# A change to a kernel

A Trainium2 kernel in raw Bass. Each change is traced through the code before it is run; then its result is given, and at the end why.

## The inputs

From the reference program:

~~~python
D_MODEL = 1024
BATCH = 1
SEQ = 512
DEPTH = 2
DEC_BATCH = 8
DEC_SEQ = 1
PAST_LEN = 4096
PAGE_SIZE = 128
R_HEADS = 4
R_DK = 128
R_DV = 128
G_HEADS = 4
G_EXP = 128
G_DV = 128
M_INNER = 2 * D_MODEL
M_HEADS = 4
M_DH = M_INNER // M_HEADS
M_CONV = 4
QKV_BLOCK = 4
D_FF = 2816
CHUNK = 64
EPS = 1e-6
ROPE_BASE = 10000.0
N_EVEN = (DEPTH + 1) // 2
N_ODD = DEPTH // 2
EVEN_IN = 2 * R_HEADS * (R_DK + R_DV) + 2 * G_HEADS * (G_EXP + G_DV)
EVEN_OUT = R_HEADS * R_DV + G_HEADS * G_DV
kernel_name = 'hybrid_retention_hgrn2_mlstm_macaron_step'
~~~

The reference program's inputs, by name, type and shape:

~~~text
x_prompt: float32 [1, 512, 1024]
x_sample: float32 [8, 1, 1024]
state_ret: float32 [8, 1, 4, 128, 128]
state_hgrn: float32 [8, 1, 4, 128, 128]
state_mlstm_C: float32 [8, 1, 4, 512, 512]
state_mlstm_n: float32 [8, 1, 4, 512]
state_mlstm_m: float32 [8, 1, 4]
state_mlstm_conv: float32 [8, 1, 3, 2048]
norm_g: float32 [2, 3, 1024]
final_norm_g: float32 [1024]
ffn_w_gate: float32 [2, 2, 1024, 2816]
ffn_w_up: float32 [2, 2, 1024, 2816]
ffn_w_down: float32 [2, 2, 2816, 1024]
ev_w_in: float32 [1, 1024, 4096]
ev_w_out: float32 [1, 1024, 1024]
ret_norm_g: float32 [1, 4, 128]
hg_norm_g: float32 [1, 4, 128]
hg_lb_logits: float32 [3, 512]
ml_w_in: float32 [1, 1024, 4096]
ml_conv_w: float32 [1, 4, 2048]
ml_conv_b: float32 [1, 2048]
ml_w_q: float32 [1, 512, 4, 4]
ml_w_k: float32 [1, 512, 4, 4]
ml_w_v: float32 [1, 512, 4, 4]
ml_w_ig: float32 [1, 6144, 4]
ml_b_ig: float32 [1, 4]
ml_w_fg: float32 [1, 6144, 4]
ml_b_fg: float32 [1, 4]
ml_norm_g: float32 [1, 4, 512]
ml_skip: float32 [1, 2048]
ml_w_down: float32 [1, 2048, 1024]
~~~

## The kernel

This version passes the check below. Parts that the changes do not touch are left out, as marked.

~~~python
import math
from contextlib import ExitStack
import numpy as np
import concourse.bass as bass
from concourse import mybir
F32 = mybir.dt.float32
F32R = mybir.dt.float32r
U32 = mybir.dt.uint32
ALU = mybir.AluOpType
ACT = mybir.ActivationFunctionType
AX = mybir.AxisListType
P = 128
DM = 1024
KD = DM // P
TP = 512
# ... lines 16 to 18 left out
NC = TP // P
# ... lines 20 to 22 left out
NH = 4
# ... lines 24 to 74 left out
def hybrid_trunk(nc, a, o):
    ctx = ExitStack()
    with ctx:
# ... lines 78 to 87 left out
        def S(name):
            name = CARRY[name][0] if name in CARRY else name
            if name not in sems:
                sems[name] = ctx.enter_context(nc.semaphore("s_" + name))
            return sems[name]
# ... lines 93 to 148 left out
        st_out = place("st_out", [P, NH, P])
# ... lines 150 to 161 left out
        r_vtok, r_etok = (v_tok[:, :, :], lev[0][:, :].rearrange("p (c v) -> p c v", c=NC)), (e_tok[:, :, :], lev[1][:, :].rearrange("p (c v) -> p c v", c=NC))
# ... lines 163 to 244 left out
        ps = ctx.enter_context(nc.psum_tensor("ps", [P, 8, 512], F32))
# ... lines 246 to 432 left out
        def _(pool):
# ... lines 434 to 441 left out
            def state_out(r, h):
                pool.wait_ge(S("st_out"), NH * (1 - r) + h + 1)
                pool.dma_start(o[("ret_p", "hgrn_p")[r]][0, 0, h], st_out[:, h, :]).then_inc(S("st_p_sent"), 16)
# ... lines 445 to 565 left out
        def _(act):
# ... lines 567 to 677 left out
            def hgrn(h, k):
                if h < NH:
                    if k == 0:
                        act.wait_ge(S("g_b"), 2 * h + 2)
                        if h:
                            act.wait_ge(S("st_out"), h)
                        nc.scalar.activation(e_bt, e_b[:, P - 1:TP:P], ACT.Exp)
                        nc.scalar.activation(e_y[:, :], e_y[:, :], ACT.Exp).then_inc(S("g_x"), 1)
                    if k == 1:
                        act.wait_ge(S("g_tr"), h + 1)
                        nc.scalar.activation(v_tok[:, :, :], ps[:, 4, :].rearrange("p (c v) -> p c v", c=NC), ACT.Copy)
                        nc.scalar.activation(e_tok[:, :, :], ps[:, 5, :].rearrange("p (c v) -> p c v", c=NC), ACT.Copy).then_inc(S("g_vt"), 1)
                        level_exp(h, 0)
                        level_exp(h, 1)
                if k == 1 and h:
                    attended(h - 1)
                if h < NH:
                    if k == 1:
                        nc.scalar.activation(e_x[:, :], e_b, ACT.Exp).then_inc(S("g_x"), 1)
                    if k >= 2:
                        level_exp(h, 2 * k - 2)
                    if k in (2, 3):
                        level_exp(h, 2 * k - 1)
                    if k == 4 and h:
                        hgrn_root(h - 1)
            def sample_values(r):
                act.wait_ge(S("es_v"), 2 - r)
                if r == 0:
                    act.wait_ge(S("e_sent"), 16)
                nc.scalar.activation(v8e[:, :], ps[0:NS, 6, :], ACT.Copy).then_inc(S("es_ve"), 1)
                act.wait_ge(S("es_ve"), 2 - r)
                act.dma_start(e_scr[r], v8e[:, :]).then_inc(S("e_sent"), 16)
            for u in range(32):
                hi(u0 + u + 1, (u + 1) % 4, KD)
                if u == 0:
                    norm_root(1, by_rstd_e)
                if u >= 2 and u != 9:
                    shape(u - 2)
                if u == 8:
                    shape(7)
                    for h in range(NH):
                        act.wait_ge(S("g_k"), h + 1)
                        nc.scalar.activation(gf[:, h, :], gf[:, h, :], ACT.Ln, scale=lbv[:, 4, h:h + 1], bias=lbv[:, 3, h:h + 1])\
                            .then_inc(S("g_f"), 1)
                if u >= HB:
                    hgrn((u - HB) // 5, (u - HB) % 5)
                if u == 14:
                    sample_values(1)
                if u == 29:
                    sample_values(0)
                    act.wait_ge(*evicted(27))
                    for h in range(NH):
                        nc.scalar.activation(rg[:, h, :], rg[:, h, :], ACT.Silu).then_inc(S("r_g"), 1)
                if u == 31:
                    act.wait_ge(S("r_tr"), 1)
                    nc.scalar.activation(r_vtok[0], ps[:, 5, :].rearrange("p (c v) -> p c v", c=NC), ACT.Copy).then_inc(S("r_vt"), 1)
                if EV[u][0] < 2:
                    evict(u)
            def sample_root(r):
                act.wait_ge(S("es_ss"), 2 - r)
                nc.scalar.activation(qks[:, r], ps[:, 0, SS + r * 32:SS + r * 32 + 32].rearrange("p (h b) -> p h b", h=NH), ACT.Sqrt,
                                     scale=1.0 / P, bias=eps).then_inc(S("es_sd"), 1)
            def sample_high(r):
                act.wait_ge(S("es_y"), 2 - r)
                nc.scalar.activation((rq_hi, gk_hi)[r][:, :, TP:T], os[:, r], ACT.Copy).then_inc(S("es_hi"), 1)
            def head_high(t):
                act.wait_ge(S("hn_y"), (t - NH) % (2 * NH) + 1)
                nc.scalar.activation(e_hi(t)[:, 0:TP], (rv, gi)[t // NH][:, t % NH, 0:TP], ACT.Copy).then_inc(S("hn_hi"), 1)
            def ret_root(h):
                act.wait_ge(S("r_ss"), h + 1)
                nc.scalar.activation(r_sqb[h % 2][:, :], ps[:, 6 + h % 2, :], ACT.Sqrt, scale=1.0 / P, bias=eps).then_inc(S("r_sd"), 1)
            hi(first_unit["out_e"] + 1, 1, KD)
            shape(30)
            shape(31)
            hgrn_root(NH - 1)
            sample_root(1)
            for h in range(NH):
                if h + 1 < NH:
                    act.wait_ge(S("r_tr"), h + 2)
                    if h:
# ... lines 758 to 763 stand in the diff
                if h == 1:
                    act.wait_ge(S("g_nm"), NH)
                if h >= 2:
# ... lines 767 to 784 stand in the diff
                elif d + 1 == KD:
                    hi(first_unit["up1"], 0, KD)
                n_high(X_STAGE["out_e"], d)
                square(X_STAGE["out_e"], d, d % 2)
            up(1)
            down("dn1", KU, 2, KD)
            up(2)
            act.wait_ge(S("cbuf_tr"), 1)
            nc.scalar.activation(cbuf[:, :, :], ps[:, 5, 0:KM * NS * 3].rearrange("p (k c) -> p k c", k=KM), ACT.Copy).then_inc(S("cbuf"), 1)
            down("dn2", KU, 2, KD)
            u0 = first_unit["in_o"]
            for u in range(32):
                if u < 31 and u != 1:
                    hi(u0 + u + 1, (u + 1) % 4, KD)
                if u == 0:
                    norm_root(4, by_rstd)
                    hi(u0 + 2, 2, KD)
                if 2 <= u <= KM + 1:
                    act.wait_ge(S("o_cv"), u - 1)
                    nc.scalar.activation(xc[:, u - 2, :], tmp[u % 2][:, :], ACT.Silu).then_inc(S("o_xc"), 1)
                if u >= KM:
                    act.wait_ge(S("o_ev"), u + 1)
                    nc.scalar.activation(zz[:, u - KM, :], zz[:, u - KM, :], ACT.Silu).then_inc(S("o_z"), 1)
                if u == KM + 5:
                    act.wait_ge(S("gt_f"), 1)
                    link(nc.scalar.activation(gx4, lf4, ACT.Abs))
                    link(nc.scalar.activation(gx4, gx4, ACT.Exp, scale=-1.0))
                    nc.scalar.activation(gx4, gx4, ACT.Ln, bias=1.0).then_inc(S("gt_l"), 1)
                if u == KM + 12:
                    act.wait_ge(S("gt_m"), 1)
                    nc.scalar.activation(exp_m, exp_m, ACT.Exp).then_inc(S("gt_e"), 1)
                    nc.scalar.activation(m4[:, 2:5, :], m4[:, 2:5, :], ACT.Exp).then_inc(S("gt_e"), 1)
            act.wait_ge(S("gt_c"), 1)
            nc.scalar.activation(gc[:, :, :], ps[:, 1, 0:NC * NH].rearrange("p (c h) -> p c h", c=NC), ACT.Copy)
            nc.scalar.activation(nmt[:, :], ps[:, 2, 0:NH], ACT.Copy)
            nc.scalar.activation(ab[:, :, :, :], ps[:, 3, 0:NH * 3 * NS].rearrange("p (h r b) -> p h r b", h=NH, r=3), ACT.Copy)
            nc.scalar.activation(nt[:, :, :], ps[:, 0, 0:P].rearrange("p (k n) -> p k n", k=4), ACT.Copy).then_inc(S("gt_cc"), 1)
            act.wait_ge(S("gt_cc"), 1)
            KS = DH ** -0.5
            for h in range(NH):
                last = nc.scalar.activation(wcol[:, :, h], gc[:, :, h], ACT.Exp, bias=nmt[:, h:h + 1])
            link(last)
            link(nc.scalar.activation(wcol[:, :, :], wcol[:, :, :], ACT.Copy, scale=KS))
            for i in range(4):
                act.wait_ge(S("conv_tr"), i + 1)
                nc.scalar.activation(conv_o[:, i * 512:(i + 1) * 512], ps[0:11, 4 + i, :], ACT.Copy).then_inc(S("conv_o"), 1)
            def y_high(k):
                act.wait_ge(*reach("o_y", k + 1))
                nc.scalar.activation(y_hi[:, k, 0:TP], tmp[k % 2][:, 0:TP], ACT.Copy).then_inc(S("o_yh"), 1)
            def square_h(h, j):
                act.wait_ge(*reach("o_h", 4 * h + j + 1))
                if j >= 2:
                    act.wait_ge(*reach("o_sa", 3 * h + j - 1))
                nc.scalar.activation(tmp[min(j, 1)][:, 0:TP], xm[:, 4 * h + j, 0:TP], ACT.Square).then_inc(S("o_sq"), 1)
            def root(h):
                act.wait_ge(*reach("o_v", h + 1))
                nc.scalar.activation(rstd[:, 0:TP], rstd[:, 0:TP], ACT.Sqrt).then_inc(S("o_sd"), 1)
            def sample_rows(h):
                act.wait_ge(*reach("c_q", 2 * (h + 1)))
                nc.scalar.activation(h8[:, :], ps[:, 7, :], ACT.Copy).then_inc(S("o_h8e"), 1)
            def sample_square(h):
                act.wait_ge(S("s_cen"), h + 1)
                nc.scalar.activation(ps[:, 6, :], h8[:, :], ACT.Square).then_inc(S("s_sq"), 1)
            def sample_root(h):
                act.wait_ge(S("s_var"), h + 1)
                nc.scalar.activation(s8[:, 4:5], s8[:, 4:5], ACT.Sqrt).then_inc(S("s_sd"), 1)
            def sample_high(h):
                act.wait_ge(S("s_y"), h + 1)
                nc.scalar.activation(y_hi[:, 4 * h:4 * h + 4, TP:T], yst[:, :, :], ACT.Copy).then_inc(S("s_yh"), 1)
            def new_state(h, k):
                n = 4 * h + k
                act.wait_ge(*reach("o_c", n + 1))
                if n >= 2:
                    act.wait_ge(S(f"cp_sent{n % 2}"), 16 * (n // 2))
                nc.scalar.activation(st_c[:, n % 2, :], ps[:, k % 2, :], ACT.Copy).then_inc(S("c_out"), 1)
                act.wait_ge(*reach("c_out", n + 1))
                act.dma_start(o["C_p"][0, 0, h, k * P:(k + 1) * P, :], st_c[:, n % 2, :]).then_inc(S(f"cp_sent{n % 2}"), 16)
            def o_high(i):
                u = first_unit["out_o"] + i
                act.wait_ge(S(f"ld_o{i % OS}"), 16 * (i // OS + 1))
# ... lines 865 to 867 left out
            for h in range(NH):
# ... lines 869 to 911 left out
                if h:
                    sample_root(p)
                new_state(h, 1)
                new_state(h, 2)
                if h:
                    sample_high(p)
# ... lines 918 to 937 left out
            sample_root(p)
# ... lines 939 to 943 left out
            sample_high(p)
# ... lines 945 to 969 left out
        def _(dve):
# ... lines 971 to 1173 left out
            def chunk_states(h):
                dve.wait_ge(S("g_u"), h + 1)
                link(v.tensor_copy(e_s[:, 0, :], ps[:, 6, 0:P]))
                for c in range(1, NC):
                    dst = e_s[:, c, :] if c < NC - 1 else st_out[:, h, :]
# ... lines 1179 to 1181 left out
                    else:
                        ins.then_inc(S("st_out"), 1)
# ... lines 1184 to 1212 left out
            def sample_query(r):
                q, k = ((rq, rk), (gq, gk))[r]
                q, k = q[:, :, TP:T], k[:, :, TP:T]
                if r:
                    v.tensor_tensor(qs[:, r], q, fs[:, :, :], ALU.mult)
                else:
                    for h in range(NH):
                        v.tensor_scalar(qs[:, r, h, :], q[:, h, :], 1.0 - 2.0 ** (-5.0 - h), None, ALU.mult)
                v.tensor_copy(ks[:, r], k)
                v.tensor_tensor(qks[:, r], q, k, ALU.mult).then_inc(S("es_q"), 1)
            def sample_sum(r):
                at32 = lambda c: ps[:, 0, c + r * 32:c + r * 32 + 32].rearrange("p (h b) -> p h b", h=NH)
                dve.wait_ge(S("es_k"), 2 - r)
                dve.wait_ge(S("st_q"), NS * (2 - r))
                link(v.tensor_tensor(os[:, r], at32(QK), (rv, gi)[r][:, :, TP:T], ALU.mult))
                link(v.tensor_tensor(os[:, r], at32(QS), os[:, r], ALU.add))
                v.tensor_tensor(qs[:, r], os[:, r], os[:, r], ALU.mult).then_inc(S("es_o"), 1)
            def sample_out(r):
                dve.wait_ge(S("es_sd"), 2 - r)
                link(v.reciprocal(qks[:, r], qks[:, r]))
                link(v.tensor_tensor(os[:, r], os[:, r], qks[:, r], ALU.mult))
                g = vec1[:, V_RET + NH * r:V_RET + NH * (r + 1)].rearrange("p (h a) -> p h a", a=1).to_broadcast([P, NH, NS])
                link(v.tensor_tensor(os[:, r], os[:, r], g, ALU.mult))
                if r == 0:
                    v.tensor_tensor(os[:, 0], os[:, 0], rg[:, :, TP:T], ALU.mult).then_inc(S("es_y"), 1)
                else:
                    v.tensor_tensor(os[:, 1, 0:NH - 1], os[:, 1, 0:NH - 1], gq[:, 0:NH - 1, TP:T], ALU.mult)
                    v.tensor_tensor(os[:, 1, NH - 1, :], os[:, 1, NH - 1, :], ggx[:, TP:T], ALU.mult).then_inc(S("es_y"), 1)
            def sample_low(r):
                dve.wait_ge(S("es_hi"), 2 - r)
                v.tensor_tensor((rv_lo, gi_lo)[r][:, :, TP:T], os[:, r], (rq_hi, gk_hi)[r][:, :, TP:T].bitcast(F32), ALU.subtract)\
                    .then_inc(S("es_lo"), 1)
            kdec = tab[:, E_KDEC:E_KDEC + NC * NH].rearrange("p (c h) -> p c h", h=NH)
            def ret_keys(h):
                dve.wait_ge(S("r_tr"), h + 1)
                if h >= 2:
                    dve.wait_ge(S("r_st"), h - 1)
                v.tensor_tensor(r_etok[h % 2], ps[:, 4, :].rearrange("p (c k) -> p c k", c=NC),
                                kdec[:, :, h:h + 1].to_broadcast([P, NC, P]), ALU.mult).then_inc(S("r_kd"), 1)
            for u in range(32):
                lo(u0 + u + 1, (u + 1) % 4, KD)
                if u == 1:
                    norm(1, by_rstd_e)
                    dve.wait_ge(S("r_ev"), 2)
                if u:
                    evict(u - 1)
                if u == 9:
                    dve.wait_ge(S("ld_tab"), 16)
                if u == 11:
                    for e in (E_COS, E_SIN):
                        v.tensor_tensor(two(tab[:, e:e + T]), two(tab[:, e:e + T]), by_rstd_e, ALU.mult).then_inc(S("e_tr"), 1)
                if u == 12:
                    dve.wait_ge(S("e_tr"), 2)
                if u >= HB:
                    hgrn((u - HB) // 5, (u - HB) % 5)
                if u:
                    after(u - 1)
                if u >= 3:
                    gate_key(u - 3)
                if u == 9:
                    sample_query(1)
                if u == 24:
                    dve.wait_ge(S("e_rot"), 2 * NH)
                    sample_query(0)
                if u == 29:
                    sample_sum(1)
                if u == 31:
                    ret_keys(0)
            def decayed(h):
                at = 0
                for c in range(NC):
                    n = TP - c * P
                    src = ps[:, min(c + 1, 3), c // 3 * 2 * P:c // 3 * 2 * P + n]
                    dve.wait_ge(S("r_s"), NC * h + (c + 1 if c < 2 else NC))
                    if h and c == 0:
                        dve.wait_ge(S("r_pv"), h)
                    v.tensor_tensor(e_p[:, at:at + n], src, tab[:, E_D + h * TP:E_D + h * TP + n], ALU.mult).then_inc(S("r_p"), 1)
                    at += n
            def ret_state(h):
# ... lines 1292 to 1298 stand in the diff
                link(v.scalar_tensor_tensor(rv[:, h, 0:TP], rv[:, h, 0:TP], vec1[:, V_RET + h:V_RET + h + 1], r_sqb[h % 2][:, :], ALU.mult, ALU.mult))
            def gated(t):
                src, gate = ((rv, rg[:, t % NH, :]), (gi, gg(t % NH)))[t // NH]
                src = src[:, t % NH, 0:TP]
                if t // NH == 0:
                    dve.wait_ge(S("r_g"), t + 1)
                v.tensor_tensor(src, src, gate[:, 0:TP], ALU.mult).then_inc(S("hn_y"), 1)
            def head_low(t):
                dve.wait_ge(S("hn_hi"), (t - NH) % (2 * NH) + 1)
                v.tensor_tensor(e_lo(t)[:, 0:TP], (rv, gi)[t // NH][:, t % NH, 0:TP], e_hi(t)[:, 0:TP].bitcast(F32), ALU.subtract)\
                    .then_inc(S("hn_lo"), 1)
            evict(31)
            for h in range(NH):
# ... lines 1312 to 1339 stand in the diff
            head_low(1)
            sample_sum(0)
            ret_norm(3)
            gated(3)
            head_low(2)
            sample_out(0)
            head_low(3)
            sample_low(0)
            acc_clear(X_STAGE["out_e"])
            for d in range(KD):
                if 2 <= d + 1 < KD:
                    lo(first_unit["out_e"] + d + 1, (d + 1) % 2, KD)
                elif d + 1 == KD:
                    lo(first_unit["up1"], 0, KD)
                xd = x[:, d:d + 1, :].rearrange("p a (h t) -> p (a h) t", h=2)
                dve.wait_ge(S("w_mm"), first_unit["out_e"] + d + 1)
                v.scalar_tensor_tensor(xd, pair(OUT_E[d]), 1.0, xd, ALU.mult, ALU.add).then_inc(S("x_add"), 1)
                n_low(X_STAGE["out_e"], d)
                acc_add(X_STAGE["out_e"], d, d % 2)
            up(1)
            down("dn1", KU, 2, KD, 0.5)
            up(2)
            down("dn2", KU, 2, KD, 0.5)
            u0 = first_unit["in_o"]
            dve.wait_ge(S("cbuf"), 1)
            def convolve(k):
                dve.wait_ge(S("o_ev"), k + 1)
                if k >= 2:
                    dve.wait_ge(S("o_xc"), k - 1)
                y = tmp[k % 2]
                w = lambda j: vec2[:, V_CW + j * KM + k:V_CW + j * KM + k + 1]
                link(v.tensor_scalar(y[:, :], xm[:, k, :], w(3), vec2[:, V_CB + k:V_CB + k + 1], ALU.mult, ALU.add))
                for j in (2, 1, 0):
                    back = 3 - j
                    v.scalar_tensor_tensor(y[:, TP:T], cbuf[:, k, j:NS * 3:3], w(j), y[:, TP:T], ALU.mult, ALU.add)
                    ins = v.scalar_tensor_tensor(y[:, back:TP], xm[:, k, 0:TP - back], w(j), y[:, back:TP], ALU.mult, ALU.add)
                    if j:
                        link(ins)
                    else:
                        ins.then_inc(S("o_cv"), 1)
            for u in range(32):
                if u < 31 and u != 1:
                    lo(u0 + u + 1, (u + 1) % 4, KD)
                if u == 0:
                    lo(u0 + 2, 2, KD)
                    norm(4, by_rstd)
                    dve.wait_ge(S("r_ev"), 5)
                dve.wait_ge(S("w_mm"), u0 + u + 1)
                v.tensor_tensor(two((xm, zz)[u // KM][:, u % KM, :]), pair(u % 4), by_rstd, ALU.mult).then_inc(S("o_ev"), 1)
                if 1 <= u <= KM:
                    convolve(u - 1)
                if u == KM + 2:
                    v.tensor_reduce(gsel, ident.rearrange("p (g r) -> p r g", g=4)[:, 0:2 * NH, :], AX.X, ALU.add)
                    dve.wait_ge(S("gt_mm"), 1)
                    v.tensor_copy(two(g_parts), pair(3)).then_inc(S("gt_g8"), 1)
                    dve.wait_ge(S("gt_fg"), 1)
                    dve.wait_ge(S("ld_b4"), 48)
                    v.tensor_copy(two(gi4), pair(3)[32:32 + NH])
                    v.tensor_scalar(two(lf4), pair(3)[0:NH], b4[:, 1:2], None, ALU.add).then_inc(S("gt_f"), 1)
                if u == KM + 8:
                    v.tensor_scalar(gi4, gi4, b4[:, 0:1], None, ALU.add)
                    dve.wait_ge(S("gt_l"), 1)
                    link(v.scalar_tensor_tensor(lf4, lf4, 0.0, gx4, ALU.min, ALU.subtract))
                    bb, gg4 = gx4[:, 0:TP], gi4[:, 0:TP]
                    link(v.tensor_tensor_scan(bb, ones[0:NH, 0:1].to_broadcast([NH, TP]), lf4[:, 0:TP], 0.0, ALU.mult, ALU.add))
                    link(v.tensor_tensor(gg4, gg4, bb, ALU.subtract))
                    mm4 = lf4[:, 0:TP]
                    link(v.tensor_tensor_scan(mm4, gg4, gg4, 0.0, ALU.max, ALU.max))
                    v.tensor_tensor(b4[:, 2:3], bb[:, TP - 1:TP], mm4[:, TP - 1:TP], ALU.add)
                    v.scalar_tensor_tensor(exp_m, bb, -1.0, mm4, ALU.mult, ALU.subtract)
                    v.tensor_scalar(neg_m, mm4, -1.0, None, ALU.mult)
                    link(v.tensor_tensor(m4[:, 5, :], lf4[:, TP:T], m4[:, 0, :], ALU.add))
                    link(v.tensor_tensor(m4[:, 1, :], m4[:, 5, :], gi4[:, TP:T], ALU.max))
                    link(v.tensor_tensor(m4[:, 2, :], m4[:, 5, :], m4[:, 1, :], ALU.subtract))
                    v.tensor_tensor(m4[:, 3, :], gi4[:, TP:T], m4[:, 1, :], ALU.subtract)
                    v.tensor_scalar(m4[:, 4, :], m4[:, 1, :], -1.0, None, ALU.mult).then_inc(S("gt_m"), 1)
            dve.wait_ge(S("gt_cc"), 1)
            def samples(h, b):
                for n in range(4 * (NS * h + b), 4 * (NS * h + b + 1)):
# ... lines 1419 to 1615 left out
        def _(pe):
            mm = nc.tensor.matmul
            def three(u, j, kt, k0, rhs_hi, rhs_lo, out, start, stop, ready=None, count=None):
                pe.wait_ge(S("w_lo"), u + 1)
                for k in range(kt):
# ... lines 1621 to 1623 left out
                    for n, (w, r) in enumerate(((w_hi, rhs_hi), (w_hi, rhs_lo), (w_lo, rhs_hi))):
                        for t in range(2):
                            last = mm(out[:, t, :], w[:, j % 2, c], r[:, k0 + k, t * HT:(t + 1) * HT],
                                      start=start and k == 0 and n == 0, stop=stop and k == kt - 1 and n == 2)
                last.then_inc(S("w_mm"), 1)
            def norm_sums(s):
                pe.wait_ge(S("x_acc"), (KD + 1) * (s + 1))
                for t in range(2):
                    last = mm(pair(3)[:, t, :], ones[:, :], acc[:, t * HT:(t + 1) * HT], start=True, stop=True)
# ... lines 1633 to 1671 left out
            for k in range(KD):
# ... lines 1673 to 1676 left out
                for u in range(2):
                    if k == 0:
                        pe.wait_ge(S("w_lo"), u + 1)
                    for n, (w, r) in enumerate(((w_hi, n_hi), (w_hi, n_lo), (w_lo, n_hi))):
                        for t in range(2):
                            last = mm(pair(u)[:, t, :], w[:, u, c], r[:, k, t * HT:(t + 1) * HT], start=k == 0 and n == 0, stop=k == KD - 1 and n == 2)
# ... lines 1683 to 1697 left out
            def hgrn_update(h):
# ... lines 1699 to 1701 left out
                if h:
                    pe.wait_ge(S("st_out"), h)
                for c in range(NC):
                    last = mm(ps[:, 6, c * P:(c + 1) * P], e_tok[:, c, :], v_tok[:, c, :], start=True, stop=True)
                last.then_inc(S("g_u"), 1)
            def level(h, n):
# ... lines 1708 to 1711 left out
                for c in range(NC):
                    cc = slice(c * P, (c + 1) * P)
                    l, r = (lev[n % 2][:, cc],) * 2 if n < NL else (gk[:, h, cc], gq[:, h, cc])
                    last = mm(ps[:, 4 + n % 2, cc], l, r, start=True, stop=True)
                last.then_inc(S("g_s"), 1)
            def hgrn_out(h):
                pe.wait_ge(S("g_cp"), (NL + 1) * (h + 1))
                pe.wait_ge(S("g_qk"), 2 * h + 2)
                pe.wait_ge(S("st_out"), h + 1)
                if h:
                    pe.wait_ge(S("g_sd"), h)
                for c in range(NC):
                    cc = slice(c * P, (c + 1) * P)
                    last = mm(ps[:, 7, cc], v_tok[:, c, :], e_w(h)[:, cc], start=True, stop=c == 0)
                    if c:
                        last = mm(ps[:, 7, cc], e_s[:, c - 1, :], e_x[:, cc], start=False, stop=True)
                last.then_inc(S("g_pv"), 1)
            def hgrn(h, k):
# ... lines 1730 to 1734 left out
                if k == 1:
# ... lines 1736 to 1738 left out
                        level(h, 1)
                    if h:
                        pe.wait_ge(S("g_o"), h)
                        mm(ps[:, 7, :], ones[:, :], sqb[:, :], start=True, stop=True).then_inc(S("g_ss"), 1)
                if k >= 2 and h < NH:
                    level(h, 2 * k - 2)
                    level(h, 2 * k - 1)
            def sample_values(r):
                if r:
                    pe.wait_ge(S("st_out"), 1)
                else:
                    pe.wait_ge(S("st_out"), NH)
                src = (rv, gi)[r]
                for h in range(NH):
                    last = nc.tensor.transpose(ps[0:NS, 6, h * P:(h + 1) * P], src[:, h, TP:T], ident)
                last.then_inc(S("es_v"), 1)
            def sample_keys(r):
                pe.wait_ge(S("es_q"), 2 - r)
                mm(ps[:, 0, QK + r * 32:QK + r * 32 + 32], ones[:, :], qks[:, r].rearrange("p h b -> p (h b)"), start=True, stop=True)\
                    .then_inc(S("es_k"), 1)
            def state_q(m):
                r, b = 1 - m // NS, m % NS
                pe.wait_ge(S(f"u_slot{m % 4}"), 16 * (m // 4 + 1))
                for h in range(NH):
                    at32 = QS + r * 32 + h * NS + b
                    last = mm(ps[:, 0, at32:at32 + 1], e_ring[:, m % 4, h, :], qs[:, r, h, b:b + 1], start=True, stop=True)
                last.then_inc(S("st_q"), 1)
            def sample_squares(r):
                pe.wait_ge(S("es_o"), 2 - r)
                mm(ps[:, 0, SS + r * 32:SS + r * 32 + 32], ones[:, :], qs[:, r].rearrange("p h b -> p (h b)"), start=True, stop=True)\
                    .then_inc(S("es_ss"), 1)
            def ret_columns(h):
                if h:
                    pe.wait_ge(S("r_vt"), h)
                    pe.wait_ge(S("r_kd"), h)
                else:
                    pe.wait_ge(S("g_cp"), (NL + 1) * NH)
                for c in range(NC):
                    nc.tensor.transpose(ps[:, 4, c * P:(c + 1) * P], rk[:, h, c * P:(c + 1) * P], ident)
                for c in range(NC):
                    last = nc.tensor.transpose(ps[:, 5, c * P:(c + 1) * P], rv[:, h, c * P:(c + 1) * P], ident)
                last.then_inc(S("r_tr"), 1)
            u0 = first_unit["in_e"]
            for u in range(32):
                if u == 0:
                    pe.wait_ge(S("x_add"), KD + 7)
                if u >= 3:
                    pe.wait_ge(*evicted(0 if u == 4 else u - 2))
                if u == 30:
                    pe.wait_ge(S("es_o"), 1)
                three(u0 + u, u, KD, 0, n_hi, n_lo, pair(slot_e(u)), True, True, "xn" if u == 0 else None, KD)
                if u == 0:
                    norm_sums(1)
                if u % 2 and u >= HB:
                    pe.wait_ge(*evicted(u - 1))
                if u >= HB:
                    hgrn((u - HB) // 5, (u - HB) % 5)
                if u == 11:
                    sample_keys(1)
                if u == 13:
                    sample_values(1)
                if u in (13, 15, 17, 19):
                    state_q(u - 13)
                    state_q(u - 12)
                if u == 25:
                    sample_keys(0)
                if u == 27:
                    for m in range(NS, NS + 4):
                        state_q(m)
                if u == 28:
                    sample_values(0)
                if u == 29:
                    sample_squares(1)
                if u == 30:
                    pe.wait_ge(S("e_rot"), 2 * NH)
                    ret_columns(0)
            for h in range(NH):
                for c in range(NC):
                    n = TP - c * P
# ... lines 1818 to 1824 stand in the diff
                if h + 1 < NH:
                    ret_columns(h + 1)
                pe.wait_ge(S("r_vt"), h + 1)
                if h == 0:
                    pe.wait_ge(S("es_ve"), 2)
                elif h == 1:
                    pe.wait_ge(S("g_sd"), NH)
                else:
                    pe.wait_ge(S("r_sd"), h - 1)
                at = 0
                for c in range(NC):
                    pe.wait_ge(S("r_p"), NC * h + c + 1)
                    last = mm(ps[:, 6 + h % 2, c * P:TP], r_vtok[h % 2][:, c, :], e_p[:, at:at + TP - c * P], start=c == 0, stop=c == NC - 1)
# ... lines 1838 to 1850 stand in the diff
            mm(ps[:, 7, :], ones[:, :], r_sqb[1][:, :], start=True, stop=True).then_inc(S("r_ss"), 1)
            def out_e(d, ks, start):
                u = first_unit["out_e"] + d
                pe.wait_ge(S("w_lo"), u + 1)
                for k in ks:
                    pe.wait_ge(S("hn_lo"), (k - NH) % (2 * NH) + 1)
                    c = slice(k * P, (k + 1) * P)
                    for n, (w, r) in enumerate(((w_hi, e_hi(k)), (w_hi, e_lo(k)), (w_lo, e_hi(k)))):
                        for t in range(2):
                            last = mm(pair(OUT_E[d])[:, t, :], w[:, d % 2, c], r[:, t * HT:(t + 1) * HT],
                                      start=start and k == NH and n == 0, stop=k == NH - 1 and n == 2)
                if not start or len(ks) == KD:
                    last.then_inc(S("w_mm"), 1)
            pe.wait_ge(S("es_lo"), 1)
            out_e(0, range(NH, KD), True)
            sample_squares(0)
            pe.wait_ge(S("st_out"), 2 * NH)
            out_e(1, range(NH, KD), True)
            pe.wait_ge(S("es_lo"), 2)
            out_e(0, range(NH), False)
            out_e(1, range(NH), False)
            for d in range(2, KD):
                if d == 2:
                    pe.wait_ge(S("r_sd"), NH)
                if d >= 4:
                    pe.wait_ge(S("x_add"), KD * X_STAGE["out_e"] + d - 3)
                out_e(d, [k for k in range(NH, KD)] + [k for k in range(NH)], True)
            up(1, 2)
            down("dn1", KU, 2, h_hi, h_lo, "h_lo", KF)
            up(2, 3)
            pe.wait_ge(S("ld_conv"), 16)
            pe.wait_ge(S("g_r"), 3 * KF)
            for k in range(KM):
                last = nc.tensor.transpose(ps[:, 5, k * NS * 3:(k + 1) * NS * 3], c_stage[:, k * P:(k + 1) * P], ident[0:NS * 3, 0:NS * 3])
            last.then_inc(S("cbuf_tr"), 1)
            down("dn2", KU, 2, h_hi, h_lo, "h_lo", 2 * KF)
            first_units("in_o", 4, 7)
            with nc.tensor.Fori(1, 4) as i:
                for j in range(4):
                    three(first_unit["in_o"] + 4 * i + j, j, KD, 0, n_hi, n_lo, pair(j), True, True)
            for j in range(2):
                three(first_unit["in_o"] + KM + j, j, KD, 0, n_hi, n_lo, pair(j), True, True)
            pe.wait_ge(S("o_xc"), KM)
            for k in range(0, KM, 4):
                for s, src in enumerate((xc, xm)):
                    for t in range(2):
                        for g in range(4):
                            last = mm(pair(3)[32 * g:32 * g + NS, t, :], gw[:, s, k + g, :], src[:, k + g, t * HT:(t + 1) * HT],
                                      start=k == 0 and s == 0, stop=k == KM - 4 and s == 1)
            last.then_inc(S("gt_mm"), 1)
            three(first_unit["in_o"] + KM + 2, 2, KD, 0, n_hi, n_lo, pair(2), True, True)
            pe.wait_ge(S("gt_g8"), 1)
            for t in range(2):
                for r in range(2):
                    last = mm(pair(3)[32 * r:32 * r + NH, t, :], gsel[:, (1 - r) * NH:(2 - r) * NH], g_parts[:, t * HT:(t + 1) * HT],
                              start=True, stop=True)
            last.then_inc(S("gt_fg"), 1)
            pe.wait_ge(S("gt_f"), 1)
            three(first_unit["in_o"] + KM + 3, 3, KD, 0, n_hi, n_lo, pair(3), True, True)
            with nc.tensor.Fori(1, 4) as i:
                for j in range(4):
                    three(first_unit["in_o"] + KM + 4 * i + j, j, KD, 0, n_hi, n_lo, pair(j), True, True)
            pe.wait_ge(S("o_z"), KM)
            pe.wait_ge(S("gt_m"), 1)
            pe.wait_ge(S("gt_e"), 2)
            pe.wait_ge(S("ld_n"), 16)
            for k in range(4):
                nc.tensor.transpose(ps[:, 0, k * 32:(k + 1) * 32], n_tok[:, k * P:(k + 1) * P], ident[32:64, 32:64])
            for c in range(NC):
                nc.tensor.transpose(ps[:, 1, c * NH:(c + 1) * NH], gi4[:, c * P:(c + 1) * P], ident[0:NH, 0:NH])
            sel = lambda h, r=0: pers[r:r + NH, C_SEL + h * P:C_SEL + (h + 1) * P]
            for h in range(NH):
                mm(ps[:, 2, h:h + 1], sel(h, 96), neg_m[:, TP - 1:TP], start=True, stop=True)
                last = mm(ps[:, 3, h * 3 * NS:(h + 1) * 3 * NS], sel(h), m4[:, 2:5, :].rearrange("p r b -> p (r b)"), start=True, stop=True)
            last.then_inc(S("gt_c"), 1)
            for i in range(4):
                for j in range(4):
                    last = nc.tensor.transpose(ps[0:11, 4 + i, j * P:(j + 1) * P], xm[:, 4 * i + j, TP - 3:T], ident)
                last.then_inc(S("conv_tr"), 1)
            pe.wait_ge(S("conv_o"), 4)
            pe.wait_ge(S("gt_cc"), 1)
            def gather(h, half):
                pe.wait_ge(*reach("c_qk", 4 * (NS * h + 4 * half + 4)))
                for g in range(4):
                    last = mm(ps[32 * g:32 * g + 2, 7, :], pers[:, C_EYE + half * NS:C_EYE + half * NS + 2], qc[g], start=False, stop=half == 1)
                last.then_inc(S("c_q"), 1)
            def gather_new(h):
# ... lines 1938 to 1940 left out
                mm(ps[:, 7, :], dg[:, :], v8[:, h % 2, :], start=True, stop=False)
# ... lines 1942 to 1946 left out
            def square_sum(h):
                pe.wait_ge(*reach("o_sa", 3 * (h + 1)))
                pe.wait_ge(*reach("o_ne", h + 1))
                mm(ps[:, 6, :], ones[:, :], tmp[0][:, 0:TP], start=True, stop=True).then_inc(S("o_ss"), 1)
            for h in range(NH):
                p = h - 1
                pe.wait_ge(*reach("o_bd", h + 1))
                for t in range(8):
# ... lines 1955 to 1959 left out
                    for i in range(2):
                        last = mm(pair(t % 3)[:, i, :], bd[:, t % 2, j, :], xc[:, 4 * h + j, i * HT:(i + 1) * HT], start=True, stop=True)
                    last.then_inc(S("o_qk"), 1)
                pe.wait_ge(*reach("o_qke", 8 * (h + 1)))
                for c in range(5):
# ... lines 1965 to 1968 left out
                    for j in range(4):
                        js = slice(j * P, (j + 1) * P)
                        if c < NC:
                            mm(ps[0:m, 2 * (c % 2), js], xc[:, 4 * h + j, cols], bd[:, 1, j, :], start=True, stop=True)
                        last = mm(ps[0:m, 2 * (c % 2) + 1, js], xm[:, 4 * h + j, cols], bd[:, 2, j, :], start=True, stop=True)
# ... lines 1974 to 1978 left out
                    if c == 1:
                        mm(ps[:, 4, :], sel(h, 96), neg_m, start=True, stop=True).then_inc(S("o_row"), 1)
                pe.wait_ge(*reach("o_nm", h + 1))
                def inside(c):
                    if c >= 2:
                        pe.wait_ge(*reach("o_p", NC * h + c - 1))
                    for j in range(4):
                        last = mm(ps[:, 4 + c % 2, 0:TP - c * P], mk[:, j, c * P:(c + 1) * P], mq[:, j, c * P:TP], start=j == 0, stop=j == 3)
# ... lines 1987 to 1991 left out
                for k in range(4):
                    last = mm(ps[:, 3, 0:2 * NS], ones[:, :], pnk[:, k, :], start=k == 0, stop=k == 3)
# ... lines 1994 to 1996 left out
                def state(k):
                    if k >= 2:
                        pe.wait_ge(*reach("c_out", 4 * h + k - 1))
                    for c in range(NC):
                        last = mm(ps[:, k % 2, :], k_tok[:, c, k * P:(k + 1) * P], m_vtok[:, c, :], start=c == 0, stop=c == NC - 1)
# ... lines 2002 to 2011 left out
                for v in range(-1, 4):
                    at = 0
                    if v == -1:
                        mm(ps[:, 5, :], sel(h, 64), exp_m, start=True, stop=True).then_inc(S("o_gu"), 1)
                        for c in range(NC):
                            last = mm(ps[:, 4, c * P:TP], ones[:, :], m_p[:, at:at + TP - c * P], start=c == 0, stop=c == NC - 1)
# ... lines 2018 to 2028 left out
                    for c in range(NC):
                        last = mm(ps[:, v, c * P:TP], m_vtok[:, c, v * P:(v + 1) * P], m_p[:, at:at + TP - c * P], start=c == 0, stop=c == NC - 1)
# ... lines 2031 to 2035 left out
                for k in range(4):
                    last = mm(ps[:, 6, k:k + 1], k_tok[:, 0, k * P:(k + 1) * P], ones[:, 0:1], start=True, stop=True)
                last.then_inc(S("o_n"), 1)
            def out_unit(i):
# ... lines 2040 to 2049 left out
                for k in range(4):
                    c = slice(k * P, (k + 1) * P)
                    for n, (w, r) in enumerate(((o_hi, y_hi), (o_hi, y_lo), (o_lo, y_hi))):
                        for t in range(2):
                            last = mm(pair(d % 4)[:, t, :], w[:, i % OS, c], r[:, 4 * q + k, t * HT:(t + 1) * HT],
# ... lines 2055 to 2091 left out
            for c in range(5):
                rows = P if c < NC else NS
                last = mm(ps[0:rows, 0, c:c + 1], acc[:, c * P:c * P + rows], ones[:, 0:1], start=True, stop=True)
# ... lines 2095 to 2123 left out
~~~

## The check

Each version is built for the chip and then run in the instruction-level simulator with its race detector on. The run must end, and the outputs must be finite and agree with the reference within bounds. A version can fail by a data race, a semaphore race, a deadlock, NaN or inf, wrong values, a read of memory that it has not written, or a refusal by the build. The simulator fills memory that was never written with NaN and refuses most reads of bytes that still belong to an earlier tile.

## Change 1, to the kernel above

~~~diff
--- before.py
+++ after.py
@@ -758,6 +758,15 @@
                         act.wait_ge(S("r_st"), h)
                     nc.scalar.activation(r_vtok[(h + 1) % 2], ps[:, 5, :].rearrange("p (c v) -> p c v", c=NC), ACT.Copy)\
                         .then_inc(S("r_vt"), 1)
+                if h == 2:
+                    head_high(NH + 1)
+                if h == 3:
+                    head_high(NH + 2)
+                    head_high(NH + 3)
+                if h >= 2:
+                    ret_root(h - 1)
+                if h == 3:
+                    head_high(0)
                 act.wait_ge(S("r_pv"), h + 1)
                 if h == 0:
                     act.wait_ge(S("g_pv"), NH)
@@ -767,18 +776,16 @@
                     act.wait_ge(S("hn_y"), NH + h - 1)
                 nc.scalar.activation(r_sqb[h % 2][:, :], ps[:, 6 + h % 2, :], ACT.Square)
                 nc.scalar.activation(rv[:, h, 0:TP], ps[:, 6 + h % 2, :], ACT.Copy).then_inc(S("r_o"), 1)
-                if h == 0:
+                if h == 1:
                     sample_high(1)
-                if h:
-                    ret_root(h - 1)
-                head_high(NH + h)
+                    head_high(NH)
+                    ret_root(0)
+            head_high(1)
             ret_root(NH - 1)
-            for t in range(NH):
-                head_high(t)
-                if t == 1:
-                    sample_root(0)
-                if t == 2:
-                    sample_high(0)
+            sample_root(0)
+            head_high(2)
+            sample_high(0)
+            head_high(3)
             for d in range(KD):
                 if 2 <= d + 1 < KD:
                     hi(first_unit["out_e"] + d + 1, (d + 1) % 2, KD)
@@ -1292,7 +1299,7 @@
                 dve.wait_ge(S("r_st"), h + 1)
                 if h == 0:
                     dve.wait_ge(S("st_p_sent"), 16 * NH)
-                v.tensor_copy(st_out[:, h, :], ps[:, 3, 3 * P:TP]).then_inc(S("st_out"), 1)
+                v.tensor_copy(st_out[:, h, :], ps[:, 0, 0:P]).then_inc(S("st_out"), 1)
             def ret_norm(h):
                 dve.wait_ge(S("r_sd"), h + 1)
                 link(v.reciprocal(r_sqb[h % 2][:, :], r_sqb[h % 2][:, :]))
@@ -1312,28 +1319,30 @@
                 decayed(h)
                 if h + 1 < NH:
                     ret_keys(h + 1)
+                if h:
+                    ret_state(h - 1)
                 if h == 0:
                     lo(first_unit["out_e"] + 1, 1, KD)
                     hgrn_norm(NH - 1)
                     dve.wait_ge(S("g_nm"), NH)
+                if h == 1:
                     gated(NH)
                     sample_out(1)
-                ret_state(h)
-                if h == 1:
+                if h == 2:
                     gated(NH + 1)
                     gated(NH + 2)
                     head_low(NH)
                     sample_low(1)
-                if h == 2:
+                if h == 3:
                     gated(NH + 3)
-                    head_low(NH + 1)
                     ret_norm(0)
                     gated(0)
-                if h == 3:
-                    head_low(NH + 2)
-                    ret_norm(1)
-                    gated(1)
-                    head_low(NH + 3)
+                    head_low(NH + 1)
+            ret_state(NH - 1)
+            ret_norm(1)
+            gated(1)
+            head_low(NH + 2)
+            head_low(NH + 3)
             head_low(0)
             ret_norm(2)
             gated(2)
@@ -1818,7 +1827,6 @@
                     out = ps[:, min(c + 1, 3), c // 3 * 2 * P:c // 3 * 2 * P + n]
                     if h and c == 0:
                         pe.wait_ge(S("r_p"), NC * h)
-                        pe.wait_ge(S("st_out"), NH + h)
                     if h == 0 and c < 2:
                         pe.wait_ge(*evicted(30 + c))
                     mm(out, rk[:, h, c * P:(c + 1) * P], rq[:, h, c * P:TP], start=True, stop=True).then_inc(S("r_s"), 1)
@@ -1838,13 +1846,17 @@
                     at += TP - c * P
                 last.then_inc(S("r_pv"), 1)
                 pe.wait_ge(S("r_kd"), h + 1)
+                if h:
+                    pe.wait_ge(S("st_out"), NH + h)
+                else:
+                    pe.wait_ge(S("es_sd"), 1)
                 for c in range(NC):
-                    last = mm(ps[:, 3, 3 * P:TP], r_etok[h % 2][:, c, :], r_vtok[h % 2][:, c, :], start=c == 0, stop=c == NC - 1)
+                    last = mm(ps[:, 0, 0:P], r_etok[h % 2][:, c, :], r_vtok[h % 2][:, c, :], start=c == 0, stop=c == NC - 1)
                 last.then_inc(S("r_st"), 1)
                 if h:
                     pe.wait_ge(S("r_o"), h)
                     mm(ps[:, 6 + (h - 1) % 2, :], ones[:, :], r_sqb[(h - 1) % 2][:, :], start=True, stop=True).then_inc(S("r_ss"), 1)
-            pe.wait_ge(S("es_sd"), 1)
+            pe.wait_ge(S("st_out"), 2 * NH)
             for m in range(12, 16):
                 state_q(m)
             pe.wait_ge(S("r_o"), NH)
~~~

### Trace

1. Hunks in order.
- ACT, h loop top: `head_high(NH + 1)` at h=2. At h=3 `head_high` of NH+2, NH+3 and 0. `ret_root(h - 1)` for h>=2 moves ahead of the `r_pv` wait. Touches r_sqb, banks 6/7, hn_hi, r_sd.
- ACT, h loop end and tail: `sample_high(1)`, `head_high(NH)`, `ret_root(0)` at h=1. Tail is head_high(1), ret_root(3), sample_root(0), head_high(2), sample_high(0), head_high(3).
- DVE `ret_state`: reads `ps[:, 0, 0:P]` instead of bank 3, columns 384:512.
- DVE h loop: `ret_state(h - 1)` one trip late; gated, head_low and ret_norm shifted.
- PE: `st_out` wait removed before the scores; state matmul goes to bank 0, guarded by `es_sd`>=1 (h=0) or `st_out`>=NH+h. After the loop, the `es_sd` wait becomes `st_out`>=8.

2. Does the state fit bank 0? The sums `at32(QK)`, `at32(QS)` and SS live there. Constants QK, QS, SS and `slot_e` are left out. State columns are 0:128. The waits for evicted(30) before bank 1 and evicted(31) before bank 2 suggest that unit 30 uses pair 0, which spans banks 0 and 1 from column 0. Its columns would then be overwritten after `sample_keys(0)` at u=25 and `state_q` at u=27 had written data needed until `sample_sum(0)`. On that reading the sample columns lie above the pair's columns, so 0:128 is clear. This is strong circumstantial support, not a printed definition.

3. Does `start=True` damage sample data? The Trainium skill's PSUM page says the flag clears bits over the bank, not data. Every QK, QS and SS column is a single start/stop matmul, with no group left open. The four state matmuls run consecutively on PE, so nothing clears their bits between c=0 and c=3. Closed.

4. Bank 0 collisions. Before the h=0 state, readers are the eviction of 30 (waited, c=0), `sample_sum(1)` (`es_o`>=1 waited at u=30) and `sample_root(1)` on ACT (`es_sd`>=1). For h=1,2,3 the reader is ret_state(h-1): st_out 5, 6, 7 equals NH+h. After the loop `st_out`>=8 covers ret_state(3) before state_q(12..15) writes QS. `sample_sum(0)` waits `st_q` for 16. `sample_root(0)` comes after the SS matmul, and the later out_e units come after `es_lo`>=2, which follows `es_sd`=2. Closed.

5. Bank 3 with the `st_out` wait removed: scores use columns 0:256 (c=2) and 256:384 (c=3). The state no longer lives there. The remaining reader is `decayed(h-1)`, and `r_p`>=4h covers it. Closed.

6. Deadlock question, h=0 and h=1. PE h=0: ret_columns(1) has r_vt>=1, r_kd>=1; pv follows; state waits es_sd>=1, whose source sample_root(1) precedes ACT's loop. r_st=1. ACT h=0 gives r_vt=2 and r_o=1. PE h=1: r_p>=4 from decayed(0); ret_columns(2) needs r_vt 2 and r_kd 2, the latter from ret_keys(1) in DVE trip 0. DVE trip 1: decayed(1), ret_keys(2) (r_tr 3, r_st 1), ret_state(0) gives st_out=5. PE then writes state 1, and r_o>=1 permits r_ss=1. ACT h=1: r_pv 2, g_nm 4, r_o=2, sample_high(1) on es_y from `sample_out(1)` in DVE trip 1, head_high(4) on hn_y 1, ret_root(0) on r_ss 1. All satisfied.

7. h=2. PE needs r_sd>=1 (ret_root(0)), r_p 9..12, then st_out>=6 from ret_state(1) in DVE trip 2. DVE trip 2 then runs gated(5), gated(6), head_low(4) (hn_hi 1) and sample_low(1) (es_hi 1), both supplied by ACT h=1. PE takes r_o>=2 and gives r_ss=2. ACT h=2 gives r_vt=4, head_high(5) on hn_y 2, ret_root(1) on r_ss 2, and then waits hn_y>=NH+1=5.

8. Is that fifth hn_y reachable? It is gated(0), now in DVE trip 3, after decayed(3). decayed(3) needs r_pv 3 and the scores of PE h=3. PE reaches those after r_ss=2 with r_p>=12; neither needs ACT's h=2 square. ret_state(2) has r_st 3, gated(7) has no wait, ret_norm(0) has r_sd 1. So hn_y=5 arrives and ACT gives r_o=3. head_low(5) waits hn_hi 2, supplied in ACT h=2. The cycle does not close.

9. h=3 and the tail. PE pv needs r_sd>=2, now given before ACT's `r_pv` wait; state needs st_out 7; r_o>=3 gives r_ss=3. ACT h=3: head_high(6),(7), ret_root(2) on r_ss 3, head_high(0) on hn_y 5, then r_pv 4 and hn_y 6. DVE: ret_state(3) on r_st 4, ret_norm(1) on r_sd 2, gated(1) gives 6, head_low(6),(7),(0) on hn_hi 3,4,5. ACT gives r_o=4, then head_high(1) gives hn_hi 6. PE gets st_out=8, runs state_q, r_o 4, r_ss 4; ACT's ret_root(3) follows. DVE ret_norm(2), gated(2), head_low(1), sample_sum(0), ret_norm(3), gated(3). PE out_e(0) needs hn_lo 1..4, all given, then sample_squares(0) on es_o 2. ACT sample_root(0), head_high(2) (hn_y 7); DVE head_low(2), sample_out(0); ACT sample_high(0), head_high(3); DVE head_low(3), sample_low(0). No cycle.

10. Are count-based names still in order? hn_hi increments for heads 4,5,6,7,0,1,2,3; hn_y and hn_lo do the same on DVE. Each matches `(t - NH) % (2 * NH) + 1`. st_out is 4 hgrn then ret 0..3, so Pool's `state_out` thresholds hold.

11. r_sqb reuse. ret_root(1) overwrites r_sqb[1] after r_ss 2 has read it. Square h=2 overwrites r_sqb[0] after hn_y 5, past ret_norm(0). Square h=3 overwrites r_sqb[1] after hn_y 6, past ret_norm(1). ret_root(2) overwrites r_sqb[0] after r_ss 3. Banks: pv h=2 into 6 after r_sd 1, pv h=3 into 7 after r_sd 2. Closed.

12. head_high(0) now precedes ACT's h=3 square. Could `e_hi(0)`, whose placement is left out, overlay something PE still reads (rq, rk, r_vtok)? ACT has passed ret_root(2), and r_ss 3 is issued after the h=3 state. The TensorE page states that matmuls complete in program order, so all score, pv and state reads are over. head_low(0) follows ret_state(3), on r_st 4. head_high(4..7) only move later. Closed, whatever the overlay.

13. r_etok reuse: ret_keys(2) waits r_st 1, ret_keys(3) waits r_st 2. r_vtok: ACT's `r_st`>=h still stands. st_out[:, 0] is rewritten after st_p_sent 64. Each head_low reads a value ordered through hn_hi. Closed.

14. No failing place was found. The riskiest access is the state group in `ps[:, 0, 0:P]`: `es_sd`>=1 and `st_out`>=NH+h close its ordering, while column disjointness rests on hidden constants that the earlier use of pair 0 makes likely. The forecast is a pass.

Verdict before the run: it passes the check (chance of passing: 90 in 100).

### Result

The version passed the check. It also gave the right result on a Trainium2 chip.

## Why change 1 passed

A near version failed with a data race:

~~~text
PsumBankConflict: PSUM bank conflict (core 0): PE WRITE(ps) and the earlier Activation READ(ps) both use PSUM bank 0, partitions 0-31, and nothing orders them: the earlier instruction is Activation instruction #298 and engine PE is only synchronized with Activation instructions through #293.
Prior Instruction I-2913 : ACT Activation wait:S[s_es_ss]>=1 out=[dt.float32@m_qks_99_set+32:[[64, 128], [1, 32]]] in=[dt.float32@ps_set+424:[[4096, 128], [1, 32]], dt.float32@m_lbv_54_set:[[32, 128], [1, 1]], 0.0078125, 0] func=ActivationFunctionType.Sqrt  update:S[s_es_sd]++1
[cut]
~~~

From that version to this one:

~~~diff
--- before.py
+++ after.py
@@ -1849,4 +1849,6 @@
                 if h:
                     pe.wait_ge(S("st_out"), NH + h)
+                else:
+                    pe.wait_ge(S("es_sd"), 1)
                 for c in range(NC):
                     last = mm(ps[:, 0, 0:P], r_etok[h % 2][:, c, :], r_vtok[h % 2][:, c, :], start=c == 0, stop=c == NC - 1)
@@ -1855,5 +1857,5 @@
                     pe.wait_ge(S("r_o"), h)
                     mm(ps[:, 6 + (h - 1) % 2, :], ones[:, :], r_sqb[(h - 1) % 2][:, :], start=True, stop=True).then_inc(S("r_ss"), 1)
-            pe.wait_ge(S("es_sd"), 1)
+            pe.wait_ge(S("st_out"), 2 * NH)
             for m in range(12, 16):
                 state_q(m)
~~~

The change moves the retention state group from `ps[:, 3, 3 * P:TP]` to `ps[:, 0, 0:P]`, a bank that also holds the decode samples' sums. The place most easily broken is the first group, at h=0. ACT's `sample_root(1)` reads `ps[:, 0, SS + r * 32:SS + r * 32 + 32]` there, and no `ret_state` has yet run whose `st_out` count could stand between them. `pe.wait_ge(S("es_sd"), 1)` before the h=0 group orders that read, since the same Sqrt increments `es_sd`.

The near version lacked this `else` branch and kept the `es_sd` wait only after the loop, ahead of `state_q(12)`. Its message names the pair's reader outright: the Sqrt that waits `s_es_ss` >= 1 and updates `s_es_sd`, reading bank 0, against a PE write. The rule, from the message and the PSUM page, is that ordering goes by bank and quadrant, so disjoint columns do not help. The PE instruction is not named; it is likely the h=0 state matmul.

For h>=1, `pe.wait_ge(S("st_out"), NH + h)` orders each group after the previous `ret_state`. After the loop, `st_out` >= 8 covers the last `ret_state` before `state_q` writes bank 0.

The trace in hindsight. The forecast was right. Step 4 decided it: it names `sample_root(1)` on ACT with `es_sd`>=1 for h=0, and counts 5, 6, 7, then 8, for `st_out`. The message confirms that pair. Steps 6 to 9 follow the waits through all four trips without a cycle, as the run bears out.

One sentence is false. Step 12 says "head_high(4..7) only move later". That holds for heads 4, 5 and 6, but `head_high(NH + 3)` moves earlier: from the end of ACT's h=3 trip, after `ret_root(2)`, to its top, before `ret_root(2)` and the `r_pv` wait. The argument from r_ss 3 therefore does not cover head 7, and "Closed, whatever the overlay" did not follow for it; only the passing run settles it.

Step 2 rested on a guess about the left-out `QK`, `QS` and `SS`. The message's reader at `ps_set+424` puts SS above column 128, and the passing run settles the rest of that doubt. Step 12's unseen overlay of `e_hi(0)` is settled likewise.

To carry over. When a PSUM result moves into a bank that other engines still read, list every reader of the whole bank, whatever its columns, and find the wait that orders the first write after each, especially on the first loop trip, where the loop's own semaphore does not yet help.
